# A change to a kernel

A Trainium2 kernel in Tile. Each change is traced through the code before it is run; then its result is given, and at the end why.

## The inputs

From the reference program:

~~~python
D_MODEL = 1024
BATCH = 1
SEQ = 1024
DEPTH = 1
HEAD_DIM = 64
N_META = 16
BLOCK = 128
NEG_INF = -1e30
SWA_WINDOW = 128
SWA_Q_HEADS = 8
SWA_KV_HEADS = 2
SWA_GROUP = SWA_Q_HEADS // SWA_KV_HEADS
FOX_HEADS = 8
LRU_WIDTH = D_MODEL // 2
LRU_BLOCKS = 8
LRU_BLOCK_DIM = LRU_WIDTH // LRU_BLOCKS
CONV_WIDTH = 4
LRU_C = 8.0
REL_BUCKETS = 32
REL_MAX_DIST = 128
D_FF = ((-(-8 * D_MODEL // 3)) + 255) // 256 * 256
N_BRANCH = 3
SPLIT_SIZES = (
    SWA_Q_HEADS * HEAD_DIM,
    SWA_KV_HEADS * HEAD_DIM,
    SWA_KV_HEADS * HEAD_DIM,
    FOX_HEADS * HEAD_DIM,
    FOX_HEADS * HEAD_DIM,
    FOX_HEADS * HEAD_DIM,
    FOX_HEADS,
    LRU_WIDTH,
    LRU_WIDTH,
    N_BRANCH * D_MODEL,
)
IN_COLS = sum(SPLIT_SIZES)
kernel_name = "hybrid_swa_fox_rglru_block"
_drawn_inputs = setup_inputs
def setup_inputs(seed: int = 0) -> dict:
    key = jax.random.key(seed)
    ks = jax.random.split(key, 24)
    f32 = jnp.float32
    nrm = lambda k, shape, scale: jax.random.normal(k, shape, f32) * scale
    u = jax.random.uniform(ks[10], (DEPTH, LRU_WIDTH), f32, 0.9, 0.999)
    a0 = u ** (1.0 / LRU_C)
    return {
        "x": nrm(ks[0], (BATCH, SEQ, D_MODEL), 1.0),
        "meta_tokens": nrm(ks[1], (N_META, D_MODEL), 1.0),
        "rel_bias_table": nrm(ks[2], (REL_BUCKETS, SWA_Q_HEADS), 0.5),
        "norm_mix": 1.0 + nrm(ks[3], (DEPTH, D_MODEL), 0.02),
        "w_in": nrm(ks[4], (DEPTH, D_MODEL, IN_COLS), D_MODEL ** -0.5),
        "swa_sinks": nrm(ks[5], (DEPTH, SWA_Q_HEADS), 0.5),
        "fox_forget_bias": 2.0 + 3.0 * jax.random.uniform(ks[6], (DEPTH, FOX_HEADS), f32),
        "conv_w": nrm(ks[7], (DEPTH, CONV_WIDTH, LRU_WIDTH), CONV_WIDTH ** -0.5),
        "conv_b": nrm(ks[8], (DEPTH, LRU_WIDTH), 0.02),
        "lru_w_r": nrm(ks[9], (DEPTH, LRU_BLOCKS, LRU_BLOCK_DIM, LRU_BLOCK_DIM), LRU_BLOCK_DIM ** -0.5),
        "lru_b_r": nrm(ks[11], (DEPTH, LRU_WIDTH), 0.02),
        "lru_w_i": nrm(ks[12], (DEPTH, LRU_BLOCKS, LRU_BLOCK_DIM, LRU_BLOCK_DIM), LRU_BLOCK_DIM ** -0.5),
        "lru_b_i": nrm(ks[13], (DEPTH, LRU_WIDTH), 0.02),
        "lru_lambda": jnp.log(a0) - jnp.log1p(-a0),
        "w_branch": nrm(ks[14], (DEPTH, N_BRANCH, LRU_WIDTH, D_MODEL), LRU_WIDTH ** -0.5),
        "w_out": nrm(ks[15], (DEPTH, D_MODEL, D_MODEL), D_MODEL ** -0.5),
        "norm_ffn": 1.0 + nrm(ks[16], (DEPTH, D_MODEL), 0.02),
        "w_ffn_in": nrm(ks[17], (DEPTH, D_MODEL, 2 * D_FF), D_MODEL ** -0.5),
        "w_ffn_out": nrm(ks[18], (DEPTH, D_FF, D_MODEL), D_FF ** -0.5),
        "norm_final": 1.0 + nrm(ks[19], (D_MODEL,), 0.02),
    }
def setup_inputs(seed=0):
    import zlib
    import numpy as np
    out = dict(_drawn_inputs(seed))
    spreads = {}
    factors = {'norm_mix': 6.586,
     'swa_sinks': 8.0,
     'lru_b_r': 23.992,
     'lru_b_i': 21.561,
     'norm_ffn': 15.717,
     'norm_final': 8.028,
     'rel_bias_table': 3.207,
     'conv_b': 3.552}
    for name, (base, spread) in spreads.items():
        noise = np.random.default_rng([zlib.crc32(name.encode()), seed]).standard_normal(out[name].shape)
        drawn = base * np.exp(spread * noise) if base else spread * noise
        out[name] = __import__('jax').numpy.asarray(drawn.astype(out[name].dtype))
    for name, factor in factors.items():
        out[name] = (out[name] * factor).astype(out[name].dtype)
    return out
~~~

## The kernel

This version passes the check below. Parts that the changes do not touch are left out, as marked.

~~~python
import math
from contextlib import ExitStack
import concourse.bass as bass
import concourse.tile as tile
from concourse import mybir
from concourse.masks import make_identity
from concourse._compat import with_exitstack
F32 = mybir.dt.float32
F32R = mybir.dt.float32r
AF = mybir.ActivationFunctionType
ALU = mybir.AluOpType
PSUM = bass.MemoryType.PSUM
DRAM = bass.MemoryType.DRAM
P = 128
D = 1024
KT = D // P
NM = 16
S = 1024
T = NM + S
NB = S // P
W0 = NM + 512
WS = 576
LINE = 512
LEAD = LINE // 4 - NM
DFF = 2816
NF = DFF // P
NEG = -1e30
EPS = 1e-6
SCALE = 0.125
QA, KA, QF, KF, XC, YC, GT = 0, 4, 5, 9, 13, 17, 21
P_CW, P_CB, P_BR, P_BI, P_LM, P_NF = 0, 16, 20, 24, 28, 32
LRU_GAP = 3500.0
GAPS = (850.0, 480.0)
CREDIT = 8
LAG = 2
FOX_PIECES = [[144], [272], [400], [272, 256], [272, 384], [400, 384], [400, 512], [272, 384, 384]]
def f32(ap):
    return ap.bitcast(F32)
@with_exitstack
def hybrid_block(ctx, tc, h_in, w_in, w_v0, w_v1, w_bd, par, rows, gains, relt, onehot,
                 maskrow, cmask, w_br, w_out, w_fi, w_fo, out):
    nc = tc.nc
    act, dve, pool, pe = nc.scalar, nc.vector, nc.gpsimd, nc.tensor
    def dma(dst, src):
        nc.sync.dma_start(f32(dst) if dst.dtype == F32R else dst, f32(src) if src.dtype == F32R else src)
    def pad(pool, n):
        pool.tile([P, n // 4], F32, name=f"pad{uid[0]}")
        uid[0] += 1
    uid = [0]
    cp = ctx.enter_context(tc.tile_pool(name="const", bufs=1, side="left"))
    wp = ctx.enter_context(tc.tile_pool(name="wstream", bufs=2, side="left"))
    zp = ctx.enter_context(tc.tile_pool(name="z", bufs=2, side="left"))
    edge = ctx.enter_context(tc.tile_pool(name="edge", bufs=1, side="right"))
# ... lines 54 to 56 left out
    up = ctxu.enter_context(tc.tile_pool(name="u", bufs=4, side="left"))
    ctx1 = ctx.enter_context(ExitStack())
    pp = ctx.enter_context(tc.tile_pool(name="psum", bufs=1, space=PSUM))
    dp = ctx.enter_context(tc.tile_pool(name="dram", bufs=1, space=DRAM))
    def nm(s):
        uid[0] += 1
        return f"{s}_{uid[0]}"
    def bank(tag, bufs, label):
        return pp.tile([P, 512], F32, tag=tag, bufs=bufs, name=nm(tag + label))
    mm_bank = lambda label="": bank("mm", 3, label)
    sc_bank = lambda label="": bank("sc", 2, label)
    tr_bank = lambda label="": bank("tr", 2, label)
    o_bank = lambda label="": bank("ob", 1, label)
    epst = cp.tile([P, 1], F32, name="epst")
    dve.memset(epst, EPS)
    warm = cp.tile([P, 1], F32, name="warm")
    act.activation(warm, epst, AF.Sqrt)
    ident = cp.tile([P, P], F32, name="ident")
    make_identity(nc, ident)
    cmt = cp.tile([P, P], F32, name="cmt")
    part = cp.tile([P, 40], F32, name="part")
    rowt = cp.tile([P, 16], F32, name="rowt")
    nsink = cp.tile([P, 8], F32, name="nsink")
    zall = cp.tile([P, 9, 8], F32, name="zall")
    lsc = cp.tile([P, 2, 4], F32, name="lsc")
    gz = dp.tile([24, P, S], F32, name="gz")
    vs = dp.tile([9, P, 10, P], F32, name="vs")
    osp = dp.tile([3, 2, 4, P, S], F32, name="osp")
    h1s = dp.tile([8, P, D], F32, name="h1s")
    cums = dp.tile([8, T], F32, name="cums")
    bts = dp.tile([8, 383], F32, name="bts")
    bss = dp.tile([P, 8, 383], F32, name="bss")
    def split(hi, lo, src, scale=None, pin=False):
        if scale is None:
            a = act.activation(hi, src, AF.Copy)
            i = dve.tensor_tensor(lo, src, f32(hi), ALU.subtract)
            if pin:
                tc.keep_in_program_order(i)
        else:
            a = act.activation(hi, src, AF.Copy, scale=scale)
            i = dve.scalar_tensor_tensor(lo, src, scale, f32(hi), ALU.mult, ALU.subtract)
        return a.ins, i.ins
    def load_w(src, n, pl=None, tag="w", bufs=None, lo_on_pool=False):
        pl = pl or wp
        kw = {} if bufs is None else dict(bufs=bufs)
        if n == D:
            raw = wp.tile([P, n], F32, tag="wr", name=nm("wr"))
        else:
            raw = pl.tile([P, n], F32, tag=tag + "r", name=nm(tag + "r"), **kw)
        dma(raw, src)
        hi = pl.tile([P, n], F32R, tag=tag + "h", name=nm(tag + "h"), **kw)
        lo = pl.tile([P, n], F32R, tag=tag + "l", name=nm(tag + "l"), **kw)
        if lo_on_pool:
            act.activation(hi, raw, AF.Copy)
            pool.tensor_tensor(lo, raw, f32(hi), ALU.subtract)
        else:
            split(hi, lo, raw)
        return hi, lo
    def mm3(ps, terms, first=True):
        n = 3 * len(terms)
        cost = ps.shape[-1] / 2.4 + 3
        i = 0
        for ah, al, bh, bl in terms:
            for a, b in ((ah, bh), (ah, bl), (al, bh)):
                pe.matmul(ps, a, b, start=first and i == 0, stop=i == n - 1, skip_group_check=not first)
                i += 1
            yield 3 * cost
    def run(gen):
        for _ in gen:
            pass
    def log_sigmoid(dst, z, pl, shape):
        e, s, s2, a = (pl.tile(shape, F32, name=nm("ls")) for _ in range(4))
        dve.scalar_tensor_tensor(e, z, -1.0, z, ALU.mult, ALU.min)
        act.activation(e, e, AF.Exp)
        dve.tensor_scalar(s, e, 2.0, None, ALU.add)
# ... lines 132 to 138 left out
        dve.tensor_tensor(a, a, s, ALU.mult)
        dve.tensor_scalar(s, z, 0.0, None, ALU.min)
        dve.scalar_tensor_tensor(dst, a, -2.0, s, ALU.mult, ALU.add)
    def rstd_from(q, n):
        e = cp.tile([P, 1], F32, tag="re", bufs=4, name=nm("re"))
        r = cp.tile([P, 1], F32, tag="rs", bufs=4, name=nm("rs"))
        first = q[:n, 0:1]
        if q.shape[-1] > 2:
            tc.keep_in_program_order(dve.tensor_tensor(r[:n], first, q[:n, 1:2], ALU.add))
            first = r[:n]
        dve.tensor_scalar(e[:n], first, 1.0 / D, EPS, ALU.mult, ALU.add)
        act.activation(r[:n], q[:n, -1:], AF.Sqrt, bias=e[:n], scale=1.0 / D)
        dve.reciprocal(r[:n], r[:n])
        return r
    def rstd_of(x, n, junk):
        q = cp.tile([P, 2], F32, tag="sq2", bufs=4, name=nm("sq"))
        for i in range(2):
            act.activation(junk[i], x[i], AF.Square, accum_out=q[:n, i:i + 1])
        return rstd_from(q, n)
    def halves(x):
        return x[:, :512], x[:, 512:]
    def to_feature_major(xg, n, uh, ul, off):
        for half in range(2):
            pt = tr_bank()
            for i in range(4):
                k = 4 * half + i
                pe.transpose(pt[:, i * P:i * P + n], xg[:n, k * P:(k + 1) * P], ident[:n, :n])
            src = pt.rearrange("p (i q) -> p i q", i=4)[:, :, :n]
            ks = slice(4 * half, 4 * half + 4)
            split(uh[:, ks, off:off + n], ul[:, ks, off:off + n], src)
    def u_tile(c, a):
        if c:
            return up.tile([P, KT, 512], F32R, tag="u1", bufs=2, name=f"u{a}1")
        t = up.tile([P, LEAD + KT * WS + NM], F32R, tag="u0", bufs=2, name=f"u{a}0")
        return t[:, LEAD:LEAD + KT * WS].rearrange("p (k t) -> p k t", k=KT)
    uh = [u_tile(c, "h") for c in range(2)]
    ul = [u_tile(c, "l") for c in range(2)]
    FULL = ((0, 0, 272, 0), (0, 272, 256, 272), (1, 0, 512, 528))
    REAL = ((0, NM, 512, 0), (1, 0, 512, 512))
    def proj_chunk(j, w, chunk, sink):
        c, off, n, t0 = chunk
        ps = mm_bank(f"_w{j}")
        yield from mm3(ps[:, :n], [(w[0][:, k * P:(k + 1) * P], w[1][:, k * P:(k + 1) * P],
                                    uh[c][:, k, off:off + n], ul[c][:, k, off:off + n]) for k in range(KT)])
        sink(ps, n, t0)
    def proj(j, chunks, sink, w=None):
        w = w or load_w(w_in[j], D)
        for chunk in chunks:
            yield from proj_chunk(j, w, chunk, sink)
    done = set()
    def drive(main, side, gap):
        more = True
        def step():
            nonlocal more
            try:
                return next(main)
            except StopIteration:
                more = False
                return 0
        credit = 0
        for key in side:
            while key is not None and key not in done and more:
                credit = min(credit + step(), CREDIT * gap())
            assert key is None or key in done, key
            while more and credit < gap():
# ... lines 204 to 208 left out
    def x_sinks(pl, m):
        xr = pl.tile([P, 3 + T], F32, tag="xr", bufs=4, name=nm("xr"))
        y = pl.tile([P, S], F32, tag="y", bufs=4, name=nm("y"))
        pool.memset(xr[:, 0:3], 0.0)
        lru_in[m] = (xr, y)
        def xsink(ps, n, t0):
            act.activation(xr[:, 3 + t0:3 + t0 + n], ps[:, :n], AF.Copy)
        def ysink(ps, n, t0):
            act.activation(y[:, t0:t0 + n], ps[:, :n], AF.Copy)
        return xsink, ysink
    ra = ctx1.enter_context(tc.tile_pool(name="ra", bufs=1, side="right", reuse_waits="tile"))
    pad(ra, 128)
    with tc.tile_pool(name="r0", bufs=1, side="right", reuse_waits="tile") as r0:
        gbc = r0.tile([P, D], F32, name="gbc")
        def rows_of(t):
            return (NM, 0) if t == 0 else (P, NM + (t - 1) * P)
        def load_x(t):
            n, t0 = rows_of(t)
            xt = r0.tile([P, D], F32, tag="xt", bufs=4, name=nm("xt"))
            dma(xt[:n], h_in[t0:t0 + n])
            return xt
        def norm_in(t, xt):
            to_feature_major(*normed(t, xt))
        def normed(t, xt):
            n, t0 = rows_of(t)
            c, off = (0, t0) if t0 < W0 else (1, t0 - W0)
            xg = r0.tile([P, D], F32, tag="xg", bufs=3, name=nm("xg"))
            q = cp.tile([P, 1], F32, tag="sq", bufs=4, name=nm("sq"))
            act.activation(xg[:n], xt[:n], AF.Square, accum_out=q[:n])
            act.activation(q[:n], q[:n], AF.Sqrt, bias=epst[:n], scale=1.0 / D)
            dve.reciprocal(q[:n], q[:n])
            for x, y, z in zip(*(halves(v[:n]) for v in (xg, xt, gbc))):
                dve.scalar_tensor_tensor(x, y, q[:n], z, ALU.mult, ALU.mult)
            return xg, n, uh[c], ul[c], off
        xts = [load_x(t) for t in range(2)]
        dma(gbc, gains[0:1].partition_broadcast(P))
        xts.append(load_x(2))
        n0, n1 = normed(0, xts[0]), normed(1, xts[1])
        to_feature_major(*n1)
# ... lines 248 to 251 left out
        rt = r0.tile([32, 8], F32, name="rt")
        oh = r0.tile([32, 383], F32, name="oh")
        mr = r0.tile([8, 383], F32, name="mr")
# ... lines 255 to 257 left out
        pb = sc_bank()
        pe.matmul(pb[:8, :383], rt, oh, start=True, stop=True)
        dve.tensor_tensor(mr, pb[:8, :383], mr, ALU.add)
        sinks = [x_sinks(ra, m) for m in range(2)]
        wx = [load_w(w_in[XC + m], D, r0, f"x{m}", lo_on_pool=True) for m in range(2)]
        xs34 = [load_x(t) for t in (3, 4)]
        n34 = [normed(t, xs34[t - 3]) for t in (3, 4)]
# ... lines 265 to 271 left out
        xs56 = [load_x(t) for t in (5, 6)]
        wy = [load_w(w_in[YC + m], D, lo_on_pool=True) for m in range(2)]
        for t in range(5, 7):
            norm_in(t, xs56[t - 5])
# ... lines 276 to 283 left out
        bb = r0.tile([P, 8, 383], F32, name="bb")
# ... lines 285 to 291 left out
    r1 = ctx1.enter_context(tc.tile_pool(name="r1", bufs=1, side="right", reuse_waits="tile"))
    def lru(m, bdh, bdl):
# ... lines 294 to 296 left out
        def t1(tag, dt=F32):
            return r1.tile([P, T], dt, tag=tag, bufs=1, name=nm(tag))
# ... lines 299 to 302 left out
        xh, xl = t1("xh", F32R), t1("xl", F32R)
        split(xh, xl, x)
        yield None
        th = t1("th")[:, :S]
# ... lines 307 to 312 left out
        for dst, gi, b in ((r, 0, P_BR), (g, 1, P_BI)):
            col = slice((2 * m + gi) * P, (2 * m + gi + 1) * P)
            for t0, n in ((0, 272), (272, 256), (528, 512)):
                ps = sc_bank()
                run(mm3(ps[:, :n], [(bdh[:, col], bdl[:, col], xh[:, t0:t0 + n], xl[:, t0:t0 + n])]))
                act.activation(dst[:, t0:t0 + n], ps[:, :n], AF.Sigmoid, bias=pc(b))
                yield None
        w = t1("q")
# ... lines 321 to 329 left out
        dve.tensor_tensor_scan(hs, r, g, 0.0, ALU.mult, ALU.add)
        dve.scalar_tensor_tensor(y, hs[:, NM:T], 0.5, y, ALU.mult, ALU.mult)
        yield None
        ch, cl = t1("xh", F32R), t1("xl", F32R)
        split(ch[:, :S], cl[:, :S], y)
        dma(osp[2, 0, m], ch[:, :S])
        dma(osp[2, 1, m], cl[:, :S])
        yield None
    def lru_side():
        bdh, bdl = load_w(w_bd, D, r1, "bd")
        pad(r1, 448)
        log_sigmoid(lsc[:, 1], part[:, P_LM:P_LM + 4], r1, [P, 4])
        dve.tensor_scalar(lsc[:, 0], lsc[:, 1], -4.0, None, ALU.mult)
        dve.tensor_scalar(lsc[:, 1], lsc[:, 1], 8.0, None, ALU.mult)
        for m in range(4):
            yield ("lru", m)
            yield from lru(m, bdh, bdl)
    def lru_main():
# ... lines 348 to 354 left out
        lf = rv.tile([P, 9, 8], F32, name="lf")
        log_sigmoid(lf[:, 1:9], zall[:, 1:9], rv, [P, 8, 8])
        log_sigmoid(lf[:NM, 0], zall[:NM, 0], rv, [NM, 8])
        yield from proj(XC + 3, FULL, xs)
        yield from proj(YC + 3, REAL, ys)
        done.add(("lru", 3))
        cum = rv.tile([8, T], F32, name="cum")
        one = rv.tile([8, 1], F32, name="one")
        pool.memset(one, 1.0)
        for t in range(9):
            n = NM if t == 0 else P
            t0 = 0 if t == 0 else NM + (t - 1) * P
            pt = tr_bank()
            pe.transpose(pt[:8, :n], lf[:n, t], ident[:n, :n])
            dve.tensor_scalar(cum[:, t0:t0 + n], pt[:8, :n], -1.0, None, ALU.mult)
            yield 100
        dve.tensor_tensor_scan(cum, one.to_broadcast([8, T]), cum, 0.0, ALU.mult, ALU.add)
        dma(cums, cum)
        yield from values(0, w_v0, 320)
    def values(i, src, ncol):
        vh = rv.tile([P, KT, ncol], F32R, tag="vh", bufs=1, name=nm("vh"))
        vl = rv.tile([P, KT, ncol], F32R, tag="vl", bufs=1, name=nm("vl"))
        for k in range(0, KT, 2):
            raw = wp.tile([P, 2 * ncol], F32, tag="wr", name=nm("wr"))
            dma(raw, src[:, k * ncol:(k + 2) * ncol])
            split(vh[:, k:k + 2], vl[:, k:k + 2], raw.rearrange("p (k c) -> p k c", k=2))
        for t in range(9):
            n = NM if t == 0 else P
            t0 = 0 if t == 0 else NM + (t - 1) * P
            c, off = (0, t0) if t0 < W0 else (1, t0 - W0)
            ps = mm_bank(f"_v{t}")
            if t == 0:
                for k in range(KT):
                    for a, b in ((meta[:, k], vh), (meta[:, k, :NM], vl)):
                        pe.matmul(ps[:a.shape[-1], :ncol], a, b[:, k], start=k == 0 and b is vh, stop=k == KT - 1,
                                  skip_group_check=True)
                    yield 2 * (ncol / 2.4 + 3)
                low = rv.tile([NM, ncol], F32, tag="low", bufs=1, name=nm("low"))
                act.activation(low, ps[32:32 + NM, :ncol], AF.Copy)
                dve.tensor_tensor(low, ps[:NM, :ncol], low, ALU.add)
                ps = low
            else:
                yield from mm3(ps[:, :ncol], [(uh[c][:, k, off:off + P], ul[c][:, k, off:off + P],
                                               vh[:, k], vl[:, k]) for k in range(KT)])
            st = rv.tile([P, 5, 2, 64], F32R, tag="vst", bufs=2, name=nm("vst"))
            split(st[:n, :, 0], st[:n, :, 1], ps[:n, :320].rearrange("p (h d) -> p h d", h=5))
            dma(vs[t, :n, 5 * i:5 * i + 5], st[:n].rearrange("p h a d -> p h (a d)"))
            if ncol > 320:
                dve.tensor_tensor(zall[:n, t], ps[:n, 320:328], rowt[:n, 8:16], ALU.add)
    with tc.tile_pool(name="rv", bufs=1, side="right", reuse_waits="tile") as rv:
        meta = rv.tile([P, KT, 32 + NM], F32R, name="meta")
        for i, x in enumerate((uh[0], uh[0], ul[0])):
            act.activation(meta[:, :, i * NM:i * NM + NM], x[:, :, :NM], AF.Copy)
        drive(lru_main(), lru_side(), lambda: LRU_GAP)
    ctx1.close()
    with ExitStack() as ctx2:
        r2 = ctx2.enter_context(tc.tile_pool(name="r2", bufs=1, side="right", reuse_waits="tile"))
        rq = ctx2.enter_context(tc.tile_pool(name="rq", bufs=1, side="right", reuse_waits="tile"))
        rk = ctx2.enter_context(tc.tile_pool(name="rk", bufs=1, side="right", reuse_waits="tile"))
        def at(shape, dt, tag, bufs):
            return (rk if tag == "k" else rq if tag == "q" else r2).tile(shape, dt, tag=tag, bufs=bufs, name=nm(tag))
        def q_proj(j, st):
            st += [at([P, S], F32R, "q", 3) for _ in range(2)]
            def sink(ps, n, t0):
                sl = slice(t0, t0 + n)
                for h in range(2):
                    a, b = slice(64 * h, 64 * h + 64), slice(64 - 64 * h, 128 - 64 * h)
                    act.activation(st[h][a, sl], ps[a, :n], AF.Copy, scale=SCALE)
                    dve.scalar_tensor_tensor(st[h][b, sl], ps[a, :n], SCALE, f32(st[h][a, sl]),
                                             ALU.mult, ALU.subtract)
            yield from proj(j, REAL, sink)
        def k_proj(j, st):
            st += [[at([P, T], F32R, "k", 6) for _ in range(2)] for _ in range(2)]
            def sink(ps, n, t0):
                sl = slice(t0, t0 + n)
                for h in range(2):
                    a = slice(64 * h, 64 * h + 64)
                    split(st[h][0][a, sl], st[h][1][a, sl], ps[a, :n])
            yield from proj(j, FULL, sink)
            for h in range(2):
                a, b = slice(64 * h, 64 * h + 64), slice(64 - 64 * h, 128 - 64 * h)
                for x in st[h]:
                    dma(x[b], x[a])
        def load_v(h):
            v = at([P, 9, P], F32R, "v", 2)
            if h == 0:
                pad(r2, 320 + 5632)
            pool.memset(f32(v[:, 0]), 0.0)
            dma(v[:, 1:], vs[1:, :, h].rearrange("t p c -> p t c"))
            dma(v[:NM, 0], vs[0, :NM, h])
            return v
        def out_sum(ob, ot, h, q0, n):
            a, b = slice(64 * h, 64 * h + 64), slice(64 - 64 * h, 128 - 64 * h)
            o = ot[a, q0:q0 + n]
            act.activation(o, ob[b, :n], AF.Copy)
            dve.tensor_tensor(o, ob[a, :n], o, ALU.add)
        def spill_o(g, m, ot):
            for c in range(2):
                sl = slice(512 * c, 512 * c + 512)
                oh_, ol_ = at([P, 512], F32R, "ph", 3), at([P, 512], F32R, "pl", 3)
                split(oh_, ol_, ot[:, sl])
                dma(osp[g, 0, m, :, sl], oh_)
                dma(osp[g, 1, m, :, sl], ol_)
        def pv_pieces(pieces, vt, ob):
            n_mm = 2 * sum(len(g) for g in pieces)
            count = 0
            pend = []
            def pv(todo, ph, pl):
                nonlocal count
                for c, a, b, q0 in todo:
                    for x in (ph, pl):
                        pe.matmul(ob[:, q0:q0 + b - a], vt[:, c], x[:, a:b],
                                  start=count == 0, stop=count == n_mm - 1, skip_group_check=True)
                        count += 1
            for grp in pieces:
                tb = tr_bank()
                ph, pl = at([P, 512], F32R, "ph", 3), at([P, 512], F32R, "pl", 3)
                todo, col = [], 0
                for c, cols, q0 in grp:
                    w0 = col
                    for src in cols:
                        pe.transpose(tb[:, col:col + P], src, ident)
                        col += P
                    todo.append((c, w0, col, q0))
                split(ph[:, :col], pl[:, :col], tb[:, :col])
                pend.append((todo, ph, pl))
                yield None
                if len(pend) > LAG:
                    pv(*pend.pop(0))
                    yield None
            while pend:
                pv(*pend.pop(0))
                yield None
        def swa_scores(m, h, g4, qst, kst, bt, out):
            head = 2 * m + h
            kh, kl = kst[head // 4]
            sm = at([P, 3, 4], F32, "sm", 4)
            s4 = at([P, 4, 256], F32, "s", 5)
            out.append(s4)
            for jj in range(4):
                j = 4 * g4 + jj
                lo = 112 if j == 0 else 0
                k0 = P * (j - 1) + NM + lo
                nk = 256 - lo
                sc = sc_bank()
                qs = qst[h][:, P * j:P * j + P]
                pe.matmul(sc[:, :nk], qs, kh[:, k0:k0 + nk], start=True, stop=False)
                pe.matmul(sc[:, :nk], qs, kl[:, k0:k0 + nk], start=False, stop=True)
                dve.tensor_tensor_reduce(s4[:, jj, lo:], sc[:, :nk], bt[:, lo:], -1.0,
                                         nsink[:, head:head + 1], ALU.add, ALU.min, sm[:, 0, jj:jj + 1])
                act.activation(s4[:, jj, lo:], s4[:, jj, lo:], AF.Exp, bias=sm[:, 0, jj:jj + 1],
                               scale=-1.0, accum_out=sm[:, 1, jj:jj + 1])
# ... lines 507 to 510 left out
            for jj in range(4):
                lo = 112 if g4 == 0 and jj == 0 else 0
                (dve if jj % 2 else pool).tensor_scalar(s4[:, jj, lo:], s4[:, jj, lo:], sm[:, 1, jj:jj + 1],
                                                        1.0, ALU.mult, ALU.mult)
        def swa_values(m, h, g4, s4, vt, ot):
            ob = o_bank()
            pieces = []
            for grp in ((0, 1), (2, 3), (4,)):
                p = []
                for cc in grp:
                    c = 4 * g4 + cc
                    cols = []
                    if cc > 0:
                        cols.append(s4[:, cc - 1, P:256])
                    if cc < 4:
                        k0 = 112 if c == 0 else 0
                        cols.append(s4[:, cc, k0:k0 + P])
                    p.append((c, cols, P * max(cc - 1, 0)))
                pieces.append(p)
            yield from pv_pieces(pieces, vt, ob)
            out_sum(ob, ot, h, 512 * g4, 512)
        def fox_scores(h, t, qst, kst, nb, nbd, out):
            kh, kl = kst[h]
            sm = at([P, 2, 8], F32, "sm", 4)
            for i in range(2):
                j = 2 * t + i
                nk = NM + P * (j + 1)
                s = at([P, T], F32, "s", 5)
                out.append(s)
                pi = 0
                qs = qst[h][:, P * j:P * j + P]
                k0 = 0
                mx = 3e38
                for n in FOX_PIECES[j]:
                    sc = sc_bank()
                    pe.matmul(sc[:, :n], qs, kh[:, k0:k0 + n], start=True, stop=False)
                    pe.matmul(sc[:, :n], qs, kl[:, k0:k0 + n], start=False, stop=True)
                    parts = [(0, n, nb[:, k0:k0 + n])]
                    if k0 + n == nk:
                        parts = [(0, n - P, nb[:, k0:k0 + n - P]), (n - P, n, nbd[:, j * P:j * P + P])]
                    for a, b, bias in parts:
                        acc = sm[:, i, pi:pi + 1]
                        dve.tensor_tensor_reduce(s[:, k0 + a:k0 + b], sc[:, a:b], bias, -1.0,
                                                 mx, ALU.add, ALU.min, acc)
                        mx = acc
                        pi += 1
                    k0 += n
                    yield None
                den = sm[:, i, 7:8]
                act.activation(s[:, :nk], s[:, :nk], AF.Exp, bias=mx, scale=-1.0, accum_out=den)
                dve.reciprocal(den, den)
                pool.tensor_scalar(s[:, :nk], s[:, :nk], den, 1.0, ALU.mult, ALU.mult)
        def fox_values(h, t, st, vt, ot):
            ob = o_bank()
            last = 2 * t + 2
            def piece(c):
                k0 = 0 if c == 0 else NM + P * (c - 1)
                if c == last:
                    return c, [st[1][:, k0:k0 + P]], P
                return c, [st[i][:, k0:k0 + P] for i in range(2)], 0
            pieces = [[piece(0), piece(last)]]
            pieces += [[piece(x) for x in range(c, min(c + 2, last))] for c in range(1, last, 2)]
            yield from pv_pieces(pieces, vt, ob)
            out_sum(ob, ot, h, 256 * t, 256)
        def interleave(a, b):
            yield next(a)
            live = [a, iter(b)]
            while live:
                for g in list(live):
                    try:
                        yield next(g)
                    except StopIteration:
                        live.remove(g)
        stacks = {}
        def side():
            prev = iter(())
            for g in range(2):
                mixer[0] = g
                for m in range(4):
                    yield ("q", g, m)
# ... lines 591 to 593 left out
                    for h in range(2):
                        head = 2 * m + h
                        if g == 0:
                            if head % 4 == 0:
                                vt = load_v(head // 4)
                            bt = at([P, T], F32, "nb", 2)[:, :256]
                            flat = bss.rearrange("q h i -> q (h i)")
                            dma(bt, bass.AP(flat.tensor, flat.offset + head * 383 + 127,
                                            [[8 * 383 - 1, P], [1, 256]]))
                        else:
                            vt = load_v(2 + head)
                            nb = at([P, T], F32, "nb", 2)
                            dma(nb, cums[head:head + 1].partition_broadcast(P))
                            nbd = at([P, NB, P], F32, "nbd", 2)
                            pool.tensor_tensor(
                                nbd, nb[:, NM:].rearrange("p (j k) -> p j k", j=NB),
                                cmt.rearrange("p (j k) -> p j k", j=1).to_broadcast([P, NB, P]), ALU.add)
                            nbd = nbd.rearrange("p j k -> p (j k)")
                        for u in range(4 if g else 2):
                            st = []
                            if g == 0:
                                sc = swa_scores(m, h, u, qst, kst, bt, st)
                            else:
                                sc = fox_scores(h, u, qst, kst, nb, nbd, st)
                            yield from interleave(sc, prev)
                            prev = fox_values(h, u, st, vt, ot) if g else swa_values(m, h, u, st[0], vt, ot)
                            if u == (3 if g else 1) and h == 1:
                                prev = then(prev, spill_o, g, m, ot)
                        ready.add((g, m, h))
            yield from prev
        def then(gen, f, *args):
            yield from gen
            f(*args)
# ... lines 627 to 634 left out
        def gate(j):
            def zsink(ps, n, t0):
                zt = zp.tile([P, 512], F32, tag="z", bufs=2, name=nm("z"))
                act.activation(zt, ps[:, :n], AF.Copy)
                dma(gz[j, :, t0:t0 + n], zt)
            yield from proj(GT + j, REAL, zsink)
        def main():
            yield from gate(gates.pop(0))
            while crit or gates:
                if crit and (crit[0][2] is None or crit[0][2] in ready or not gates):
                    key, j, _ = crit.pop(0)
                    st = stacks[key] = []
                    yield from (q_proj if key[0] == "q" else k_proj)(j, st)
                    done.add(key)
                else:
                    yield from gate(gates.pop(0))
        drive(main(), side(), lambda: GAPS[mixer[0]])
    ctxu.close()
    ctx4 = ctx.enter_context(ExitStack())
    mp = ctx4.enter_context(tc.tile_pool(name="m4", bufs=16, side="left", reuse_waits="tile"))
    bp = ctx4.enter_context(tc.tile_pool(name="b4", bufs=8, side="right", reuse_waits="tile"))
    def hl_tile(pl):
        t = pl.tile([P, D], F32R, tag="m4", name=nm("hl"))
        return t[:, :512], t[:, 512:]
    def pair_tile(pl, **kw):
        return [pl.tile([P, D], F32R, tag="m4", name=nm("pt"), **kw).rearrange("p (k t) -> p k t", k=2)
                for a in range(2)]
    def o_tiles(pl):
        return [[pl.tile([P, S], F32R, tag="m4", name=nm("o4")) for k in range(4)]
                for a in range(2)]
    def load_o(o, g, k):
        for a in range(2):
            dma(o[a][k], osp[g, a, k])
    def fetch(g, m, tp):
        raw = (zp if g == 1 else tp).tile([P, 512], F32, tag="z", bufs=2, name=nm("wb"))
        dma(raw, w_br[g, m])
        sgs = [tp.tile([P, 512], F32, tag="sg", bufs=4, name=nm("sg")) for c in range(2)]
        for c in range(2):
            dma(sgs[c], gz[8 * g + m, :, 512 * c:512 * c + 512])
        return raw, sgs
    def branch(g, m, o, fetched, sink):
        raw, sgs = fetched
        wh, wl = (wp.tile([P, 512], F32R, tag=x, name=nm(x)) for x in ("wh", "wl"))
        split(wh, wl, raw)
        for c in range(2):
            sl = slice(512 * c, 512 * c + 512)
            sg = sgs[c]
            act.activation(sg, sg, AF.Sigmoid)
            ps = mm_bank(f"_br{g}{m}")
            run(mm3(ps, [(wh[:, k * P:(k + 1) * P], wl[:, k * P:(k + 1) * P], o[0][k][:, sl], o[1][k][:, sl])
                         for k in range(4)]))
            sink(c, sl, ps, sg)
    macc = []
    with tc.tile_pool(name="r3", bufs=16, side="right", reuse_waits="tile") as r3:
        oA, oC, oF = o_tiles(r3), o_tiles(r3), o_tiles(bp)
        for g, o in ((0, oA), (2, oC)):
            for k in range(4):
                load_o(o, g, k)
        todo = [(g, m) for m in range(8) for g in (0, 2)]
        def step(g, m, o, sink):
            i = 2 * m + g // 2
            f = ahead.pop(0)
            if i + 2 < len(todo):
                ahead.append(fetch(*todo[i + 2], r3))
            branch(g, m, o, f, sink)
        ahead = [fetch(*x, r3) for x in todo[:2]]
        for m in range(8):
            if m >= 4:
                load_o(oF, 1, m - 4)
            acc = mp.tile([P, S], F32, tag="m4", name=nm("macc"))
            macc.append(acc)
            step(0, m, oA, lambda c, sl, ps, sg: dve.tensor_tensor(acc[:, sl], ps, sg, ALU.mult))
            def sink(c, sl, ps, sg):
                dve.tensor_tensor(sg, ps, sg, ALU.mult)
                pool.tensor_tensor(acc[:, sl], sg, acc[:, sl], ALU.add)
            step(2, m, oC, sink)
    mt = [[None] * KT for _ in range(2)]
    u2 = [[], []]
    with tc.tile_pool(name="r4", bufs=1, side="right", reuse_waits="tile") as r4:
        woh = r4.tile([P, KT, D], F32R, name="woh")
        wol = r4.tile([P, KT, D], F32R, name="wol")
        with tc.tile_pool(name="r4a", bufs=1, side="right", reuse_waits="tile") as r4a:
            def fetch_f(m):
                raw = wp.tile([P, D], F32, tag="wr", name=nm("wor"))
                f = fetch(1, m, r4a)
                dma(raw, w_out[m * P:(m + 1) * P])
                return f, raw
            late = []
            ahead = fetch_f(0)
            for m in range(8):
# ... lines 725 to 727 left out
                def sink(c, sl, ps, sg):
                    dve.tensor_tensor(sg, ps, sg, ALU.mult)
                    pool.tensor_tensor(sg, sg, macc[m][:, sl], ALU.add)
                    mt[c][m] = hl_tile(mp)
                    late.append((*mt[c][m], sg))
                    if len(late) > 1:
                        split(*late.pop(0), pin=True)
                branch(1, m, oF, f, sink)
                split(woh[:, m], wol[:, m], raw)
            split(*late.pop(0))
        with tc.tile_pool(name="r4b", bufs=1, side="right", reuse_waits="tile") as r4b:
            for c in range(2):
                u2[c] = [pair_tile(mp if c else bp) for k in range(KT // 2)]
                for tt in range(4 * c, 4 * c + 4):
                    ht = r4.tile([P, D], F32, tag="ht", bufs=2, name=nm("ht"))
                    dma(ht, h_in[NM + tt * P:NM + (tt + 1) * P])
                    t0 = (tt - 4 * c) * P
                    q = slice(t0, t0 + P)
                    for half in range(2):
                        n = slice(512 * half, 512 * half + 512)
# ... lines 748 to 752 left out
                    xg = r4b.tile([P, D], F32, tag="xg", bufs=1, name=nm("xg"))
                    r = rstd_of(halves(ht), P, halves(xg))
                    dve.tensor_scalar(xg, ht, r, None, ALU.mult)
                    for half in range(2):
                        pt = tr_bank()
                        for i in range(4):
                            k = 4 * half + i
                            pe.transpose(pt[:, i * P:(i + 1) * P], xg[:, k * P:(k + 1) * P], ident)
                        for i in range(4):
                            k = 4 * half + i
                            split(*(x[:, k % 2, q] for x in u2[c][k // 2]), pt[:, i * P:(i + 1) * P],
                                  part[:, P_NF + k:P_NF + k + 1])
    NJ = NF // 2
    asp = [dp.tile([NJ, P, 512], F32, name=f"asp{i}") for i in range(7)]
    bsp = {i: dp.tile([NJ, P, 512], F32, name=f"bsp{i}") for i in (2, 3, 4, 6)}
    def sub(eng, o, a, b):
        return eng.tensor_tensor(o, a, b, ALU.subtract).ins
    def add(eng, o, a, b):
        eng.tensor_tensor(o, a, b, ALU.add)
    with tc.tile_pool(name="r5", bufs=1, side="right", reuse_waits="tile") as r5:
        def t5(tag, bufs, n=512):
            return r5.tile([P, n], F32, tag=tag, bufs=bufs, name=nm(tag))
        def product(ps, a, b, first=True):
            run(mm3(ps, [(a[:, 0, k * P:(k + 1) * P], a[:, 1, k * P:(k + 1) * P],
                          b[k // 2][0][:, k % 2], b[k // 2][1][:, k % 2]) for k in range(4)], first))
        def operand(pl, tag, bufs, src):
            t = pl.tile([P, 2, 512], F32R, tag=tag, bufs=bufs, name=nm(tag))
            split(t[:, 0], t[:, 1], src)
            return t
        def swiglu_plain(f):
            w = [load_w(w_fi[f + NF * i], D) for i in range(2)]
            at_ = []
            for c in range(2):
# ... lines 786 to 792 left out
                dve.tensor_tensor(sg, pv, sg, ALU.mult)
                at_.append(sg)
            return at_
        def fetch_fi(f, i):
            w = []
            for s in range(2):
                pl = wp if i % 2 else r5
                raw = pl.tile([P, D], F32, tag="wr", bufs=2, name=nm("wr"))
                dma(raw, w_fi[f + NF * s])
                w.append(halves(raw))
            return w
        def swiglu(f, w, bb, eng, ops=None, issue=ExitStack):
# ... lines 805 to 847 left out
        def behind(*ins):
            def issue():
                st = ExitStack()
                for i in ins:
                    st.enter_context(tc.issue_after(i))
                return st
            return issue
        def combine():
# ... lines 856 to 861 left out
            for i in range(2):
                v3 = temp()
                v2.append(temp())
                for v, x, y in zip((v3, v2[i]), b22[i], b12[i]):
                    sub(dve, v, f32(x), f32(y))
                add(dve, v3, v3, v2[i])
                for x, y in zip((v3, v2[i]), b11[i]):
                    add(dve, v2[i], x, f32(y))
                split(*t2[i], v2[i])
                split(*t3[i], v3)
            def less_t2(t, b):
                for i in range(2):
                    v = temp()
                    sub(dve, v, f32(b[i][0]), v2[i])
                    add(dve, v, v, f32(b[i][1]))
                    last = split(*t[i], v)
                return last
            last = less_t2(t1, b22)
            def rest():
                t4 = [pair_tile(mp) for _ in range(2)]
                less_t2(t4, b21)
                return t4
            return [b11, b21, b22, t1, t2, t3], last, rest
        def spill(i, j, x):
            dma(asp[i][j], x)
        def combine_w(j):
# ... lines 888 to 893 left out
            t2 = zp.tile([P, 512], F32, tag="z", bufs=2, name=nm("t2"))
# ... lines 895 to 900 left out
        def combine_a(j, a11, a21, a12, a22):
            s2 = zp.tile([P, 512], F32, tag="z", bufs=2, name=nm("t2"))
            spill(1, j, a12)
            spill(6, j, a22)
            sub(pool, a21, a11, a21)
            sub(pool, s2, a22, a21)
            add(pool, a11, s2, a11)
            sub(pool, a12, a12, s2)
            for i, x in ((2, s2), (3, a11), (4, a21), (5, a12)):
                spill(i, j, x)
# ... lines 911 to 950 left out
    with (tc.tile_pool(name="ring0", bufs=4, side="right", reuse_waits="tile") as r7,
          tc.tile_pool(name="ring1", bufs=10, side="right", reuse_waits="tile") as r8,
          tc.tile_pool(name="r6", bufs=1, side="right", reuse_waits="tile") as r6):
        def h_tile(tt, half):
            t = r6.tile([P, 512], F32, name=f"h{tt}{half}")
            dma(t, h1s[tt, :, 512 * half:512 * half + 512])
            return t
        def right_operand(i, j):
            if i in bsp:
                return bsp[i][j]
            row, half = {0: (j, 0), 1: (j + NJ, 0), 5: (j + NJ, 1)}[i]
            return w_fo[row * P:(row + 1) * P, 512 * half:512 * half + 512]
        ring = [0]
        def operands(i, j):
            raw = wp.tile([P, 2, 512], F32, tag=("wr", "wh", "wl")[j % 3], bufs=2, name=nm("raw"))
            dma(raw[:, 0], asp[i][j])
            dma(raw[:, 1], right_operand(i, j))
            pl = r7 if ring[0] % 14 < 4 else r8
            ring[0] += 1
            t = pl.tile([P, 2, 2, 512], F32R, tag="ab", name=nm("ab"))
            split(t[:, 0], t[:, 1], raw)
            return t[:, 0], t[:, 1]
        def product2(i, banks, first=True, by_token=None):
            def mm(x, ops, js):
                q = slice(x * P, (x + 1) * P)
                n = 3 * len(js)
                c = 0
                for j in js:
                    hi, lo = ops[j]
                    for a, b in ((hi, hi), (hi, lo), (lo, hi)):
                        pe.matmul(banks[x], a[:, 0, q], b[:, 1], start=first and j == 0 and c == 0,
                                  stop=j == NJ - 1 and c % 3 == 2, skip_group_check=True)
                        c += 1
# ... lines 984 to 995 left out
        sums = cp.tile([P, 8, 2], F32, name="sums")
        def total(tt, half):
            o = ho[tt][half]
            junk = r6.tile([P, 512], F32, tag="jk", bufs=2, name=nm("jk"))
            act.activation(junk, o, AF.Square, accum_out=sums[:, tt, half:half + 1])
        def finish(tt):
            r = rstd_from(sums[:, tt], P)
            for half in range(2):
                sl = slice(512 * half, 512 * half + 512)
                o = ho[tt][half]
                dve.scalar_tensor_tensor(o, o, r, gfc[:, sl], ALU.mult, ALU.mult)
                dma(out[tt * P:(tt + 1) * P, sl], o)
        product2(0, yb)
        gfc = r6.tile([P, D], F32, name="gfc")
# ... lines 1010 to 1028 left out
        for x in range(4):
            add(dve, ho[x][1], xb[x], ho[x][1])
            total(x, 1)
            finish(x)
        def last(x):
            add(dve, ho[4 + x][0], yb[x], ho[4 + x][0])
            total(4 + x, 0)
            finish(4 + x)
        product2(6, yb, False, last)
def _bias_tables():
    import numpy as np
    onehot = np.zeros((32, 383), np.float32)
    mask = np.full((1, 383), NEG, np.float32)
    for i in range(383):
        d = 255 - i
        if 0 <= d < 128:
            b = d if d < 16 else min(16 + int(math.log(d / 16) / math.log(8) * 16), 31)
            onehot[b, i] = 1.0
            mask[0, i] = 0.0
    return onehot, mask
def kernel(**inputs):
# ... lines 1050 to 1054 left out
    def tiles(x, k):
        n = x.shape[1] // P
        return x.reshape(k, P, n, P).transpose(2, 1, 0, 3).reshape(n, P, k * P)
    def kmajor(x):
        return x.reshape(KT, P, x.shape[1]).transpose(1, 0, 2).reshape(P, -1)
    def channels(x):
        return x.reshape(-1, P).T
# ... lines 1062 to 1090 left out
    for name, x in arrays.items():
        feed[f"{name}_dram"] = np.ascontiguousarray(x)
        args[name] = nc.dram_tensor(f"{name}_dram", x.shape, F32, kind="ExternalInput").ap()
    out = nc.dram_tensor("out_dram", (S, D), F32, kind="ExternalOutput").ap()
# ... lines 1095 to 1099 left out
~~~

## The check

Each version is built for the chip and then run in the instruction-level simulator with its race detector on. The run must end, and the outputs must be finite and agree with the reference within bounds. A version can fail by a data race, a semaphore race, a deadlock, NaN or inf, wrong values, a read of memory that it has not written, or a refusal by the build. The simulator fills memory that was never written with NaN and refuses most reads of bytes that still belong to an earlier tile. Tile gives a tile its slot at its first write; tiles of one tag take their slots in the order in which the code first writes them, while other ready work may be reordered; a deadlock over slots is found when the kernel is built.

## Change 1, to the kernel above

~~~diff
--- before.py
+++ after.py
@@ -30,7 +30,7 @@
 QA, KA, QF, KF, XC, YC, GT = 0, 4, 5, 9, 13, 17, 21
 P_CW, P_CB, P_BR, P_BI, P_LM, P_NF = 0, 16, 20, 24, 28, 32
 LRU_GAP = 3500.0
-GAPS = (850.0, 480.0)
+GAPS = (850.0, 590.0)
 CREDIT = 8
 LAG = 2
 FOX_PIECES = [[144], [272], [400], [272, 256], [272, 384], [400, 384], [400, 512], [272, 384, 384]]
@@ -80,7 +80,7 @@
     zall = cp.tile([P, 9, 8], F32, name="zall")
     lsc = cp.tile([P, 2, 4], F32, name="lsc")
     gz = dp.tile([24, P, S], F32, name="gz")
-    vs = dp.tile([9, P, 10, P], F32, name="vs")
+    vs = dp.tile([T, 10, P], F32, name="vs")
     osp = dp.tile([3, 2, 4, P, S], F32, name="osp")
     h1s = dp.tile([8, P, D], F32, name="h1s")
     cums = dp.tile([8, T], F32, name="cums")
@@ -398,7 +398,7 @@
                                                vh[:, k], vl[:, k]) for k in range(KT)])
             st = rv.tile([P, 5, 2, 64], F32R, tag="vst", bufs=2, name=nm("vst"))
             split(st[:n, :, 0], st[:n, :, 1], ps[:n, :320].rearrange("p (h d) -> p h d", h=5))
-            dma(vs[t, :n, 5 * i:5 * i + 5], st[:n].rearrange("p h a d -> p h (a d)"))
+            dma(vs[t0:t0 + n, 5 * i:5 * i + 5], st[:n].rearrange("p h a d -> p h (a d)"))
             if ncol > 320:
                 dve.tensor_tensor(zall[:n, t], ps[:n, 320:328], rowt[:n, 8:16], ALU.add)
     with tc.tile_pool(name="rv", bufs=1, side="right", reuse_waits="tile") as rv:
@@ -439,9 +439,13 @@
             v = at([P, 9, P], F32R, "v", 2)
             if h == 0:
                 pad(r2, 320 + 5632)
-            pool.memset(f32(v[:, 0]), 0.0)
-            dma(v[:, 1:], vs[1:, :, h].rearrange("t p c -> p t c"))
-            dma(v[:NM, 0], vs[0, :NM, h])
+            if h < 2:
+                pool.memset(f32(v[:, 0]), 0.0)
+                dma(v[:, 1:], vs[NM:, h].rearrange("(t p) c -> p t c", p=P))
+                dma(v[:NM, 0], vs[:NM, h])
+            else:
+                dma(v[:, :8], vs[:S, h].rearrange("(t p) c -> p t c", p=P))
+                dma(v[:NM, 8], vs[S:, h])
             return v
         def out_sum(ob, ot, h, q0, n):
             a, b = slice(64 * h, 64 * h + 64), slice(64 - 64 * h, 128 - 64 * h)
@@ -461,22 +465,29 @@
             pend = []
             def pv(todo, ph, pl):
                 nonlocal count
-                for c, a, b, q0 in todo:
+                for c, a, b, q0, nk in todo:
                     for x in (ph, pl):
-                        pe.matmul(ob[:, q0:q0 + b - a], vt[:, c], x[:, a:b],
+                        pe.matmul(ob[:, q0:q0 + b - a], vt[:nk, c], x[:nk, a:b],
                                   start=count == 0, stop=count == n_mm - 1, skip_group_check=True)
                         count += 1
             for grp in pieces:
                 tb = tr_bank()
                 ph, pl = at([P, 512], F32R, "ph", 3), at([P, 512], F32R, "pl", 3)
-                todo, col = [], 0
+                todo, col, full = [], 0, 0
                 for c, cols, q0 in grp:
                     w0 = col
                     for src in cols:
-                        pe.transpose(tb[:, col:col + P], src, ident)
-                        col += P
-                    todo.append((c, w0, col, q0))
-                split(ph[:, :col], pl[:, :col], tb[:, :col])
+                        nk = src.shape[-1]
+                        if nk == P:
+                            pe.transpose(tb[:, col:col + P], src, ident)
+                            full = col + P
+                        else:
+                            pe.matmul(tb[:nk, col:col + nk], src, ident[:, P - nk:], start=True, stop=True)
+                        col += nk
+                    todo.append((c, w0, col, q0, nk))
+                split(ph[:, :full], pl[:, :full], tb[:, :full])
+                if col > full:
+                    split(ph[:NM, full:col], pl[:NM, full:col], tb[:NM, full:col])
                 pend.append((todo, ph, pl))
                 yield None
                 if len(pend) > LAG:
@@ -562,14 +573,12 @@
                 pool.tensor_scalar(s[:, :nk], s[:, :nk], den, 1.0, ALU.mult, ALU.mult)
         def fox_values(h, t, st, vt, ot):
             ob = o_bank()
-            last = 2 * t + 2
+            last = 2 * t + 1
             def piece(c):
-                k0 = 0 if c == 0 else NM + P * (c - 1)
-                if c == last:
-                    return c, [st[1][:, k0:k0 + P]], P
-                return c, [st[i][:, k0:k0 + P] for i in range(2)], 0
-            pieces = [[piece(0), piece(last)]]
-            pieces += [[piece(x) for x in range(c, min(c + 2, last))] for c in range(1, last, 2)]
+                return c, [st[i][:, P * c:P * c + P] for i in range(c == last, 2)], P * (c == last)
+            pieces = [[piece(c), piece(c + 1)] for c in range(0, last - 1, 2)]
+            pieces += [[piece(last - 1), piece(last)]]
+            pieces[-1] += [(last + i, [st[i][:, P * (last + i):P * (last + i) + NM]], P * (i + 1) - NM) for i in range(2)]
             yield from pv_pieces(pieces, vt, ob)
             out_sum(ob, ot, h, 256 * t, 256)
         def interleave(a, b):
~~~

### Trace

1. The hunks in order.
- `GAPS`: FOX gap 480 to 590, read by `drive`.
- `vs`: DRAM shape [9,128,10,128] becomes [T=1040,10,128].
- `values`: the store goes to `vs[t0:t0 + n, 5*i:5*i+5]`.
- `load_v`: h<2 keeps the meta-first layout; h>=2 loads tokens 0..1023 into chunks 0..7 and tokens 1024..1039 into `v[:NM, 8]`, with no memset. Tag "v", 2 bufs.
- `pv`: operands cut to `[:nk]` partitions; bank "ob".
- Loop of `pv_pieces`: new plain matmul into `tb[:nk, col:col+nk]` (tag "tr"), second `split` into `ph`/`pl`.
- `fox_values`: `last = 2t+1`, 128-aligned key chunks, two 16-key tail pieces.

2. `GAPS`. It sets how many main steps are traced between side steps. `drive` is partly left out. The printed loop `while key is not None and key not in done and more` still holds a side step until its q and k exist, whatever the gap. A different interleaving changes the slot order, but main uses "mm", "w*", "z", "q", "k", and the value path uses "tr", "ph", "pl", "ob", "v".

3. `vs` writes. t=0 writes rows 0..15; t=1 rows 16..143; t=8 has t0=16+896=912, rows 912..1039. With i=0,1 heads 0..9 are covered; the call for i=1 lies in the left-out part of `lru_main`. Source `st[:n]` as [n,5,128] matches the destination [n,5,128].

4. `load_v`. SWA calls it with `head // 4` in {0,1}: `vs[NM:, h]` is 1024 rows = 8 x 128, the same data as the old `vs[1:, :, h]`. FOX calls it with `2 + head` in 2..9: `v[p, c]` = token 128c+p for c<8, `v[:16, 8]` = tokens 1024..1039. Partitions 16..127 of chunk 8 stay unwritten. Does anything read them? Chunk 8 arises only as `last + i` = 8 at t=3, i=1, where nk=16 and the read is `vt[:16, 8]`. The removed memset carried the first write of the slot; the DMA is now the first write and takes the slot wait.

5. Key coverage. In `fox_scores`, query block j=2t+i writes `s[:, :nk]` with nk=16+128(j+1); column index equals token index, meta included. Block i=0 needs full chunks 0..2t plus columns 128(2t+1)..+16. Block i=1 needs chunks 0..2t+1 plus 128(2t+2)..+16.
- t=0: last=1, `range(0, 0, 2)` is empty. Group: piece(0) = both blocks, q0=0; piece(1) = st[1] columns 128..255, q0=128; tails (1, st[0][128:144], q0=112) and (2, st[1][256:272], q0=240). st[0] is written to 144, st[1] to 272.
- t=1: last=3, groups [0,1] and [2,3,tails 3,4]; st[0][384:400], st[1][512:528], equal to nk=400 and 528.
- t=3: last=7, groups [0,1],[2,3],[4,5],[6,7,tails 7,8]; st[0][896:912], st[1][1024:1040].
Every read of `s` ends at or before nk. The old piece(0) read 128 columns against zero-padded values; that use is gone.

6. Is it enough to keep only 16 queries of the tail? The new matmul is `src.T @ ident[:, 112:128]`: output [16 keys, 16 columns] holding queries 112..127 of the block. Tail keys are tokens 128(j+1)+r, real position 128j+112+r, r=0..15. A query at 128j+q sees one only if q >= 112+r. For q<112 the mask `nbd` (from `cmt`) drives the exponential to 0, so those probabilities add nothing. The destination q0 = 128(i+1)-16 is 112 or 240, columns 112..127 and 240..255 of `ob`: queries 112..127 of block i. The value rows `vt[:16, last+i]` are tokens 128(last+i)+0..15, the same keys.

7. Columns of `tb`. Ordinary FOX group: 2 x 256 = 512, full=512, no second split. Last group: 256 + 128 = 384 = full, tails at 384..399 and 400..415, col=416 <= 512. First split covers [128, 0:384]; second covers [:16, 384:416], both written by the two matmuls on partitions 0..15. `pv` reads `x[:16, 384:400]` and `x[:16, 400:416]`, which the second split wrote. `nk` in `todo` is that of the last src, and each piece has one width.

8. Written-bits in `tb`. The tail matmuls use `start=True, stop=True`. The Trainium skill, "PSUM — Partial Sum Buffer", states that such a matmul clears bits, not data, over the bank on the quadrants it writes. The transposed data in columns 0..383 survives, and nothing accumulates in `tb`; each output is overwritten once. The neighbours on PE are those transposes and, from other tags, other banks.

9. Accumulation in `ob`. `n_mm` = 2 x pieces: 8 at t=0, 20 at t=3, so `stop` lands on the last tail. The first matmul is piece(0), columns 0..255, all 128 partitions (lhsT [128,128]), `start=True`. Later ones add. The tails have lhsT [16,128], so they write all 128 partitions at columns whose bits are set. A 16-row contraction may take a smaller row tile, and the same page warns that different row tiles writing one bank at once collide. Both tails start at partition 0, the same row position as the full matmuls, so they overlap the same array rows rather than sit in a separate row tile. Whether a size switch between 128 and 32 rows needs more, the Trainium skill does not say.

10. Operand legality. New matmul: `src` F32 [128,16] in SBUF (tag "s"), `ident` F32 [128,16], output F32 PSUM from partition 0; both operands share dtype and start partition. Tail `pv`: F32R on both sides, K=16, N=16, even column offsets. `vt` is DMA-filled as before, `ph`/`pl` are written by ACT and DVE as F32R. The second split reads PSUM on ACT, then DVE with one PSUM input, all from partition 0. ACT's second read of `tb` could overlap DVE's first, but Tile serialises different engines on one bank of a tile. An fp32 matmul against 1.0 and 0.0 reproduces the probabilities at least well inside any bound; `src` is finite.

11. SWA path. Every src is P wide: `s4[:, cc, 112:240]` or 128-column halves. So nk=128, full=col, and the trace is unchanged.

12. Slots. "ph"/"pl" have 3 bufs, LAG=2: three groups are pending, then `pv` frees the first before the fourth allocates. Group counts fall from 2,3,4,5 to 1,2,3,4. "v" with 2 bufs: the next head loads while `prev` reads the other. No tile grows, so no space sum arises.

13. Weighing. No certain fault was found. The riskiest new access is `vt[:nk, c]` at c=8 with the memset removed, closed by `dma(v[:NM, 8], vs[S:, h])` and nk=16. Next come the 16-row matmuls into `ob` and the dropped queries, closed by q0 = `P * (i + 1) - NM` and the causal mask. A builder refusal of the small matmuls remains possible. The version is expected to pass.

Verdict before the run: it passes the check (chance of passing: 80 in 100).

### Result

The version passed the check. It also gave the right result on a Trainium2 chip.

## Why change 1 passed

A near version read memory that it had not written, or went out of bounds:

~~~text
RuntimeError: Attempt to read data for psum tensor tr_673_4202 (id: 261) accessed memory that's potentially conflicting with
  - tr_657_4138 (line 65, id: 256)
~~~

From that version to this one:

~~~diff
--- before.py
+++ after.py
@@ -474,5 +474,5 @@
                 tb = tr_bank()
                 ph, pl = at([P, 512], F32R, "ph", 3), at([P, 512], F32R, "pl", 3)
-                todo, col = [], 0
+                todo, col, full = [], 0, 0
                 for c, cols, q0 in grp:
                     w0 = col
@@ -481,9 +481,12 @@
                         if nk == P:
                             pe.transpose(tb[:, col:col + P], src, ident)
+                            full = col + P
                         else:
                             pe.matmul(tb[:nk, col:col + nk], src, ident[:, P - nk:], start=True, stop=True)
                         col += nk
                     todo.append((c, w0, col, q0, nk))
-                split(ph[:, :col], pl[:, :col], tb[:, :col])
+                split(ph[:, :full], pl[:, :full], tb[:, :full])
+                if col > full:
+                    split(ph[:NM, full:col], pl[:NM, full:col], tb[:NM, full:col])
                 pend.append((todo, ph, pl))
                 yield None
~~~

The weak spot was the last group of each `fox_values` call. Its transposes fill `tb` on all 128 partitions up to `full` = 256 + 128 = 384. The two tail matmuls, `pe.matmul(tb[:nk, col:col + nk], ...)` with `nk` = 16, write only partitions 0..15 of columns 384..415.

The near version evacuated with `split(ph[:, :col], pl[:, :col], tb[:, :col])` at `col` = 416. That reads partitions 16..127 of those 32 columns, which this tile never wrote. The rule comes from the check: most reads of bytes that still belong to an earlier tile are refused, and this one was. The message names the read tile `tr_673_4202` and the other owner `tr_657_4138`, likely an earlier holder of the same "tr" slot; it names no columns.

The same `split` line stands in the original kernel, where every source was 128 wide and each transpose wrote all partitions up to `col`.

This version reads only what was written: `tb[:, :full]`, then `tb[:NM, full:col]`. `pv` reads the tails as `x[:nk, a:b]` and `vt[:nk, c]`, so the unwritten partitions of `ph`, `pl` and chunk 8 of `v` are never touched. The near version's stale bytes would likely have gone unused on a chip (not run).

The trace in hindsight. Step 7 decided it: `full` = 384, `col` = 416, and the second split confined to `[:16, 384:416]`. Step 13 ranked the read of `vt` at chunk 8 as riskiest and left out the read of `tb`, where the near version failed. The result settles the doubts of steps 9, 10 and 13: the build accepted the 16-row matmuls, and the chip run gave right values with them. Step 2 rested on the partly left-out `drive`, step 3 on an unseen call of `values` for i=1, and step 6 on the unprinted contents of `cmt`.

To carry over. When a change packs an output of fewer partitions beside full-height outputs in one rotating PSUM tile, list the partitions and columns each instruction writes and check that every evacuating read stays inside them. Carry the same partition cut through to the later readers of the copy.
